# A change to a kernel

A Trainium2 kernel in Tile. Each change is traced through the code before it is run; then its result is given, and at the end why.

## The inputs

From the reference program:

~~~python
D_MODEL = 1024
BATCH = 1
SEQ = 1024
DEPTH = 1
N_META = 16
GRID_W = 64
M_HEADS = 4
M_DV = 256
M_DK = 128
M_INNER = M_HEADS * M_DV
M_CONV = 3
M_CHUNK = 64
NA_HEADS = 8
NA_DH = 64
NA_INNER = NA_HEADS * NA_DH
NA_WIN_H_MAX = 8
NA_WIN_W = 16
NA_SEG_W = NA_WIN_W
NA_REGION_W = 2 * NA_WIN_W
N_BRANCH = 2
D_FF = 4 * D_MODEL
EPS = 1e-6
NEG_LOG_GATE = -1e9
OFF_MX = 0
OFF_MO = OFF_MX + M_INNER
OFF_MG = OFF_MO + M_INNER
OFF_Q = OFF_MG + 4 * M_HEADS
OFF_K = OFF_Q + NA_INNER
OFF_V = OFF_K + NA_INNER
OFF_G = OFF_V + NA_INNER
D_IN_PROJ = OFF_G + N_BRANCH * D_MODEL
kernel_name = "hybrid_mlstm_natten_block"
_first_inputs = setup_inputs
_narrow_inputs = setup_inputs
~~~

The reference program's inputs, by name, type and shape:

~~~text
x: float32 [1, 1024, 1024]
meta_tokens: float32 [16, 1024]
norm1_g: float32 [1024]
w_in: float32 [1024, 5648]
mlstm_conv_w: float32 [3, 1, 1024]
mlstm_conv_b: float32 [1024]
mlstm_wq: float32 [4, 256, 128]
mlstm_wk: float32 [4, 256, 128]
mlstm_gate_b: float32 [4, 4]
mlstm_norm_g: float32 [4, 256]
mlstm_skip: float32 [1024]
na_q_norm_g: float32 [64]
na_k_norm_g: float32 [64]
na_rpb: float32 [8, 15, 31]
na_meta_bias: float32 [8, 16]
w_branch_a: float32 [1024, 1024]
w_branch_b: float32 [512, 1024]
w_out: float32 [1024, 1024]
norm2_g: float32 [1024]
w_ff1: float32 [1024, 4096]
w_ff2: float32 [4096, 1024]
~~~

## The kernel

This version passes the check below. Parts that the changes do not touch are left out, as marked.

~~~python
from collections import deque
from contextlib import ExitStack
import numpy as np
import concourse.bass as bass
import concourse.tile as tile
from concourse import mybir
F32 = mybir.dt.float32
F32R = mybir.dt.float32r
AF = mybir.ActivationFunctionType
OP = mybir.AluOpType
PSUM = bass.MemoryType.PSUM
DRAM = bass.MemoryType.DRAM
D = 1024
S = 1024
NM = 16
L = S + NM
KC = 8
EPS = 1e-6
BIG = 1e30
NB3 = ((0, 256), (256, 384), (640, 400))
NB2 = ((NM, 512), (NM + 512, 512))
REG0 = (0, 8, 24, 32)
NSLOT = 44
FILL = (
# ... lines 25 to 34 left out
GS, GL = 6, 8
KB, FF = 2, 9
D2 = 2
NP_ = 2
AH1, AH2, NE1, NE2, ZH, BULK = 5, 2, 1, 5, 11, 3.0
TCARGS = dict(schedule_with_timeline_sim=True)
C_G1, C_G2, C_CW, C_CB, C_NG, C_SK, C_GQ, C_GK, C_GB, NCOL = 0, 8, 16, 40, 48, 56, 64, 65, 66, 67
K_ID, K_ON, K_CM, NCON = 0, 128, 256, 288
class Filler:
    def __init__(self):
        self.jobs = deque()
        self.done = set()
        self.debt = 0.0
        self.left = 0.0
        self.weight = 0.0
    def add(self, name, gen, cost):
        self.jobs.append((name, gen))
        self.left += cost
    def plan(self, weight):
        self.weight = weight
    def _step(self):
        name, gen = self.jobs[0]
        try:
            c = next(gen)
        except StopIteration:
            self.jobs.popleft()
            self.done.add(name)
            return 0.0
        self.left -= c
        return c
    def fill(self, us):
        self.debt += us
        while self.debt > 0 and self.jobs:
            self.debt -= self._step()
        if not self.jobs:
            self.debt = 0.0
    def share(self, w):
        us = self.left * min(1.0, w / max(self.weight, 1e-9))
        self.weight -= w
        self.fill(us)
    def need(self, name):
        while name not in self.done:
            self._step()
        self.debt = min(self.debt, 0.0)
class Load:
    def __init__(self):
        self.t = {"V": 0.0, "S": 0.0, "G": 0.0, "P": 0.0}
    def add(self, kind, ns):
        if kind == "P":
            self.t["P"] += ns
        else:
            self.t[kind] = max(self.t[kind], self.t["P"]) + ns
    def pick(self, options):
        return min(options, key=lambda o: max(self.t[o[0]], self.t["P"]) + o[1])
class Eng:
    FAST = ("tensor_copy", "tensor_scalar", "memset")
    def __init__(self, eng, kind, load):
        self._e, self._k, self._l = eng, kind, load
    def __getattr__(self, name):
        fn = getattr(self._e, name)
# ... lines 95 to 112 left out
class Weights:
    def __init__(self, nc, slot, raw, ahead, hi, lo):
        self.nc, self.slot, self.raw, self.ahead = nc, slot, raw, ahead
        self.hi, self.lo = hi, lo
        self.srcs = []
        self.raws = {}
        self.parts = {}
        self.n_dma = 0
        self.n_split = 0
    def add(self, src, n):
        self.srcs.append((src, n))
        return len(self.srcs) - 1
    def load_to(self, i):
        while self.n_dma <= min(i, len(self.srcs) - 1):
            src, n = self.srcs[self.n_dma]
            t = self.raw(f"wr{self.n_dma}")
            dst = t[:, 0:n * src.shape[-1]]
            if n > 1:
                dst = dst.rearrange("p (a b) -> p a b", a=n)
            self.nc.sync.dma_start(dst, src)
            self.raws[self.n_dma] = (t, n * src.shape[-1])
            self.n_dma += 1
    def split_to(self, i):
        while self.n_split <= min(i, len(self.srcs) - 1):
            j = self.n_split
            self.load_to(j + self.ahead)
            t, w = self.raws.pop(j)
            h = self.slot(f"wh{j}", F32R)
            l = self.slot(f"wl{j}", F32R)
            self.hi(h[:, 0:w], t[:, 0:w])
            self.lo(l[:, 0:w], t[:, 0:w], h[:, 0:w], 0.5)
            self.parts[j] = (h, l)
            self.n_split += 1
    def get(self, i, ahead=1):
        self.split_to(i + ahead)
        return self.parts.pop(i)
def build(tc, A, taps=None):
    nc = tc.nc
    taps = taps or {}
    load = Load()
    V, SC, GP, PE = (Eng(e, k, load) for e, k in ((nc.vector, "V"), (nc.scalar, "S"), (nc.gpsimd, "G"), (nc.tensor, "P")))
    dma = nc.sync.dma_start
    ctx = ExitStack()
    def tap(name, ap):
        if name in taps:
            dma(taps[name], ap)
    cp = ctx.enter_context(tc.tile_pool(name="const", bufs=1))
    sp = ctx.enter_context(tc.tile_pool(name="slots", bufs=NSLOT))
    psg = ctx.enter_context(tc.tile_pool(name="psg", bufs=2, space=PSUM))
    psx = ctx.enter_context(tc.tile_pool(name="psx", bufs=6, space=PSUM))
    dp = ctx.enter_context(tc.tile_pool(name="scratch", bufs=1, space=DRAM))
    qp = ctx.enter_context(tc.tile_pool(name="tiny", bufs=8))
    def slot(name, dt=F32):
        return sp.tile([128, L], dt, name=name, tag="S")
    def bank(name="x"):
        return psx.tile([128, 512], F32, name=name, tag="x")
    def gbank(name="g"):
        return psg.tile([128, 512], F32, name=name, tag="g")
    def tiny(n=1, name="tn"):
        return qp.tile([128, 8], F32, name=name, tag="tiny")[:, 0:n]
    def free(ap):
        n = 1
        for d in ap.shape[1:]:
            n *= d
        return n
    def copy(out, src, psum=False):
        n = free(out)
        k = load.pick([("V", 65 + n * (1.1 if psum else 0.55)), ("S", 90 + n * 0.85)])[0]
        if k == "V":
            V.tensor_copy(out, src)
        else:
            SC.copy(out, src)
    def either(n, bulk):
        return V if load.pick([("V", 65 + n * 1.15), ("G", (100 + n * 2.3) * bulk)])[0] == "V" else GP
    def rest(out, src, part, bulk=1.0):
        either(free(out), bulk).tensor_sub(out, src, part.bitcast(F32))
    def mm3(out, ah, al, bh, bl, first, last):
        PE.matmul(out, ah, bh, start=first, stop=False)
        PE.matmul(out, ah, bl, start=False, stop=False)
        PE.matmul(out, al, bh, start=False, stop=last)
    cols = cp.tile([128, NCOL], F32, name="cols")
    con = cp.tile([128, NCON], F32, name="con")
# ... lines 195 to 198 left out
    def load_x(t):
        if t == 0:
            dma(xt[0][NM:128, 0:D], A["x"][0:128 - NM, :])
            dma(xt[0][0:NM, 0:D], A["meta"])
        else:
            dma(xt[t][0:rows[t], 0:D], A["x"][t * 128 - NM:t * 128 - NM + rows[t], :])
# ... lines 205 to 211 left out
    ones_r = cp.tile([128, 128], F32R, name="ones_r")
    SC.copy(ones_r, con[:, K_ON:K_ON + 128])
    eps_t = cp.tile([128, 1], F32, name="eps")
    V.memset(eps_t, EPS)
    warm = cp.tile([128, 1], F32, name="warm")
    SC.activation(warm, eps_t, AF.Sqrt)
    def col(i):
        return cols[:, i:i + 1]
    F = Filler()
    W = Weights(nc, slot, slot, 1, copy, rest)
    def wcol(src, c0, kc, width=128):
        return W.add(src[:, c0:c0 + width].rearrange("(k p) c -> p k c", p=128), kc)
    def rstd(out, ss, n, p=128):
        m = ss.shape[-1]
        v = tiny(m, "rv")[0:p]
        a = tiny(m, "ra")[0:p]
        r = tiny(m, "rr")[0:p]
        V.tensor_scalar(v, ss, 1.0 / n, EPS, OP.mult, OP.add)
        SC.activation(a, v, AF.Sqrt)
        V.reciprocal(r, a)
        V.tensor_tensor(a, r, r, OP.mult)
        V.tensor_tensor(a, a, v, OP.mult)
        V.tensor_scalar(a, a, -0.5, 1.5, OP.mult, OP.add)
        V.tensor_tensor(out, r, a, OP.mult)
    w_in = A["w_in"]
    OFF_MO, OFF_MG, OFF_Q, OFF_K, OFF_V, OFF_G = 1024, 2048, 2064, 2576, 3088, 3600
# ... lines 238 to 260 left out
    ss = cp.tile([128, 16], F32, name="ss1")
    rs = cp.tile([128, 16], F32, name="rs1")
    junk = slot("junk")
    def norm1(t):
        p = rows[t]
        x_, s_, r_ = xt[t][0:p, 0:D], ss[0:p, t:t + 1], rs[0:p, t:t + 1]
        SC.activation(junk[0:p, 0:D], x_, AF.Square, accum_out=s_)
        rstd(r_, s_, D, p)
        V.tensor_scalar(x_, x_, r_, None, OP.mult)
    def transpose_group(ts):
        o = slice(ts[0] * 128, ts[-1] * 128 + rows[ts[-1]])
        n = o.stop - o.start
        for k in range(KC):
            pt = bank("pt")
            for t in ts:
                c = t * 128 - o.start
                PE.transpose(pt[:, c:c + rows[t]], xt[t][0:rows[t], k * 128:(k + 1) * 128], ident[0:rows[t], 0:rows[t]])
            g = col(C_G1 + k)
            SC.activation(xh[k][:, o], pt[:, 0:n], AF.Identity, scale=g)
            V.scalar_tensor_tensor(xl[k][:, o], pt[:, 0:n], g, xh[k][:, o].bitcast(F32), OP.mult, OP.subtract)
# ... lines 281 to 292 left out
    for src, dst in ((0, 0), (4, 64), (8, 32), (12, 96)):
        src, dst = slice(src, src + 4), slice(dst, dst + 4)
# ... lines 295 to 297 left out
    def gemm_block(wh, wl, n0, n, ks=KC, act=(xh, xl), off=0):
        ps = gbank()[:, 0:n]
        m = slice(n0 - off, n0 - off + n)
        for k in range(ks):
            c = slice(k * 128, (k + 1) * 128)
            mm3(ps, wh[:, c], wl[:, c], act[0][k][:, m], act[1][k][:, m], k == 0, k == ks - 1)
            yield 3 * n * 0.000422
        return ps
    def gemm_in(wi, blocks, evac, ks=KC, act=(xh, xl), off=0, ahead=1):
        wh, wl = W.get(wi, ahead)
        for b, (n0, n) in enumerate(blocks):
            ps = yield from gemm_block(wh, wl, n0, n, ks, act, off)
            evac(b, n0, n, ps)
    def run(gen):
        while True:
            try:
                next(gen)
            except StopIteration as e:
                return e.value
    xm = {}
    def job_xm(j):
        xm[j] = slot(f"xm{j}")
        yield from gemm_in(w_mx[j], NB3, lambda b, n0, n, ps: copy(xm[j][:, n0:n0 + n], ps, True))
    tmo = {}
    def job_mo(j):
        tmo[j] = slot(f"tmo{j}")
        yield from gemm_in(w_mo[j], NB2, lambda b, n0, n, ps: SC.activation(
            tmo[j][:, n0 - NM:n0 - NM + n], ps, AF.Tanh, scale=0.5))
    msp = ExitStack()
    mp = msp.enter_context(tc.tile_pool(name="m", bufs=2))
    masks = mp.tile([128, 256], F32, name="masks", bufs=1)
    R = 36
# ... lines 330 to 337 left out
        ts = ((2, 3, 4), (5, 6, 7, 8), ())[b]
# ... lines 339 to 349 left out
    tm = mp.tile([128, 8, 4, 2, 4], F32, name="tm", bufs=1)
    kam = mp.tile([NM, 4], F32, name="kam", bufs=1)
    decb = mp.tile([128, 8, 8], F32, name="decb", bufs=1)
    rowd = dp.tile([8, S], F32, name="rowd")
    decd = dp.tile([8, 8], F32, name="decd")
    yad = dp.tile([8, 128, S], F32, name="yad")
    def gate_math():
# ... lines 357 to 359 left out
        ch = lambda t, p=slice(0, R): t[p, NM:L].rearrange("p (c t) -> p c t", t=128)
# ... lines 361 to 379 left out
        sc = mp.tile([R, 4, 8], F32, name="gsc", bufs=1)
# ... lines 381 to 396 left out
        dm = mp.tile([R, 1], F32, name="dm", bufs=1)
# ... lines 398 to 417 left out
    LI, WI, KA, GI = 0, 1, 2, 3
    def conv(u, e):
        j = 2 * u + e
        x_, c_ = xm[j], slot(f"xc{j}")
        SC.activation(c_, x_, AF.Identity, scale=col(C_CW + 8 + j), bias=col(C_CB + j))
        V.scalar_tensor_tensor(c_[:, 1:L], x_[:, 0:L - 1], col(C_CW + j), c_[:, 1:L], OP.mult, OP.add)
        V.scalar_tensor_tensor(c_[:, 0:L - 1], x_[:, 1:L], col(C_CW + 16 + j), c_[:, 0:L - 1], OP.mult, OP.add)
        t_ = slot(f"xt{j}")
        SC.activation(t_, c_, AF.Tanh, scale=0.5)
        V.scalar_tensor_tensor(c_, t_, 1.0, c_, OP.add, OP.mult)
        sx[j] = c_
    def conv_split(u, e):
        j = 2 * u + e
        h_, l_ = slot(f"xch{j}", F32R), slot(f"xcl{j}", F32R)
        copy(h_, sx[j])
        rest(l_, sx[j], h_)
        xcs[u, e] = h_, l_
    va = lambda t: t.rearrange("p (c e) -> p c e", c=4)
    xcs = {}
    def head_a(u, after_conv=lambda: None):
        wr = mp.tile([128, 4, 128], F32, name="wqkr", tag="wqkr", bufs=1)
# ... lines 439 to 447 left out
        wqk = mp.tile([128, 1024], F32R, name="wqk", tag="wqk", bufs=1)
# ... lines 449 to 453 left out
        vm = mp.tile([NM, 2, 260], F32R, name="vmm", tag="vmm", bufs=1)
# ... lines 455 to 495 left out
    def head_b(u, xc, wv, vh, vl, vm, qk_):
        qh, ql, kf = qk_
        kh, kl = slot(f"kh{u}", F32R), slot(f"kl{u}", F32R)
# ... lines 499 to 506 left out
        kt = mp.tile([128, 1024], F32, name="kt", tag="kt", bufs=1)
# ... lines 508 to 515 left out
        kmh = mp.tile([NM, 128], F32R, name="kmh", tag="kmh", bufs=1)
        kml = mp.tile([NM, 128], F32R, name="kml", tag="kml", bufs=1)
# ... lines 518 to 545 left out
        def kw(d, c):
            h_ = mp.tile([128, 128], F32R, name="kwh", tag=f"kwh{d}")
            l_ = mp.tile([128, 128], F32R, name="kwl", tag=f"kwl{d}")
            s = tm[:, c, KA, d, u:u + 1]
            src = kt[:, c * 128:(c + 1) * 128]
            SC.activation(h_, src, AF.Copy, scale=s)
            V.scalar_tensor_tensor(l_, src, s, h_.bitcast(F32), OP.mult, OP.subtract)
            return h_, l_
        def state(d, cprev, ps, c):
            c_ = mp.tile([128, 260], F32, name="C", tag=f"C{d}")
            if cprev is None:
                V.tensor_copy(c_[:, 0:258], ps[:, 0:258])
            else:
                V.scalar_tensor_tensor(c_[:, 0:258], cprev[:, 0:258], decb[:, d * 4 + u, c:c + 1], ps[:, 0:258],
                                       OP.mult, OP.add)
            h_ = mp.tile([128, 260], F32R, name="Ch", tag=f"Ch{d}")
            l_ = mp.tile([128, 260], F32R, name="Cl", tag=f"Cl{d}")
            copy(h_[:, 0:258], c_[:, 0:258])
            rest(l_[:, 0:258], c_[:, 0:258], h_[:, 0:258], 1.0)
            return c_, h_, l_
# ... lines 566 to 569 left out
        C = [state(0, None, pu, 0), None]
        kws = [kw(0, 0), kw(1, 7)]
        seen = [False] * 8
        ssh = mp.tile([128, 8], F32, name="ssh", tag="ssh")
        rsh = mp.tile([128, 8], F32, name="rsh", tag="rsh")
        def finish(cs):
            for c in cs:
                jk = mp.tile([128, 256], F32, name="jk", tag="jk", bufs=1)
                SC.activation(jk, hv[c // 4][:, c % 4], AF.Square, accum_out=ssh[:, c:c + 1])
            for c in (cs[0], cs[2]):
                rstd(rsh[:, c:c + 2], ssh[:, c:c + 2], 256)
            for c in cs:
                V.tensor_scalar(hv[c // 4][:, c % 4], hv[c // 4][:, c % 4], rsh[:, c:c + 1], None, OP.mult)
        def finish2(cs):
            for e in range(2):
                j = 2 * u + e
                pt = bank("pt")
                for i, c in enumerate(cs):
                    PE.transpose(pt[:, i * 128:(i + 1) * 128], hv[c // 4][:, c % 4, e * 128:(e + 1) * 128], ident)
                for i in (0, 2):
                    n0 = cs[i] * 128
                    o = ya[j][:, n0:n0 + 256]
                    V.scalar_tensor_tensor(o, pt[:, i * 128:i * 128 + 256], col(C_NG + j), o, OP.mult, OP.add)
                    V.scalar_tensor_tensor(o, tmo[j][:, n0:n0 + 256], 1.0, o, OP.add, OP.mult)
        for i in range(8):
# ... lines 595 to 619 left out
            for d in range(2):
                n_ = mp.tile([128, 258], F32, name="nn", tag=f"nn{d}")
# ... lines 622 to 664 left out
        def end():
            finish2((0, 1, 6, 7))
            for j in (2 * u, 2 * u + 1):
                dma(yad[j], ya[j])
                tap(f"ya{j}", ya.pop(j))
        return end
    rpbd = dp.tile([4, 16, 8, 480], F32, name="rpbd")
    mbias = cp.tile([128, 8, NM], F32, name="mbias")
# ... lines 673 to 685 left out
    NAT = {}
    def job_na(u):
        qf = slot(f"nqf{u}")
        yield from gemm_in(w_q[u], NB2, lambda b, n0, n, ps: copy(qf[:, n0 - NM:n0 - NM + n], ps, True),
                           ahead=1)
        kf = slot(f"nkf{u}")
        yield from gemm_in(w_k[u], NB3, lambda b, n0, n, ps: copy(kf[:, n0:n0 + n], ps, True),
                           ahead=1)
        NAT[u] = (qf, kf)
    def split_v(ps, out):
        src = ps.rearrange("p (b h c) -> p b h c", h=2, c=64)
        out = out.rearrange("p (b e c) -> p b e c", e=4, c=64)
        hi = out[:, :, 0:4:3, :]
        copy(hi, src, True)
        V.tensor_sub(out[:, :, 1:3, :], src, hi.bitcast(F32))
# ... lines 701 to 719 left out
        SC.activation(sk, sk, AF.Ln, scale=1.0 / 64, bias=eps_t)
        GP.tensor_copy(sq[:, S:L], sk[:, 0:NM])
        SC.activation(sq, sq, AF.Exp, scale=-0.5)
        SC.activation(sk, sk, AF.Exp, scale=-0.5)
        for _ in range(6):
# ... lines 725 to 728 left out
        for h_ in range(2):
# ... lines 730 to 748 left out
    LOC, MET = (NM, 0), (0, 384)
    tiles = [(u, s_, h_) for u in range(4) for s_ in range(4) for h_ in range(2)]
    vreg, smat, pts, vmeta, kreg = {}, {}, {}, {}, {}
    def s0(i):
        u, s_, h_ = tiles[i]
        qs, k2, kl, vf = NAT[u]
        if h_ == 0:
            kreg[u, s_] = NP.tile([128, 2, 544], F32R, name="kreg", tag="kreg", bufs=KB)
# ... lines 757 to 783 left out
    def s1(i):
        P = PT_[i % NP_]
# ... lines 786 to 800 left out
    def s2(i):
        u, s_, h_ = tiles[i]
        vf = NAT[u][-1]
        if i % 8 == 0:
            vt = NP.tile([128, 128], F32, name="vt")
# ... lines 806 to 810 left out
            vm = NP.tile([128, 256], F32R, name="vm", tag="vm", bufs=2)
# ... lines 812 to 814 left out
        if h_ == 0:
# ... lines 816 to 820 left out
            v_ = NP.tile([128, 1024], F32R, name="vreg", tag="vreg", bufs=2)
            split_v(pv, v_)
            vreg[u, s_] = v_
        P = PT_[i % NP_]
# ... lines 825 to 836 left out
    def two(t, c, d):
        return t[:, 0:1024].rearrange("p (b q) -> p b q", q=128)[:, c:c + d + 1:d, :]
    def s3(i):
        u, s_, h_ = tiles[i]
# ... lines 841 to 858 left out
        lo_ = NP.tile([128, 256], F32, name="plo", tag="plo", bufs=2)
# ... lines 860 to 866 left out
    GE = 16 * 0.65
    GX = 24 * 1040 * 0.000422
    gated = dp.tile([8, 128, S], F32, name="gated")
    ga = {}
    def job_gb(j):
        g_ = slot(f"gb{j}")
        yield from gemm_in(w_gb[j], NB2, lambda b, n0, n, ps: SC.activation(
            g_[:, n0 - NM:n0 - NM + n], ps, AF.Tanh, scale=0.5))
        dma(gated[j], g_[:, 0:S])
    def job_ga(j):
        def ev(b, n0, n, ps):
            if j % 2 == 0:
                ga[j // 2, b] = slot(f"ga{j}{b}")
            SC.activation(ga[j // 2, b][:, (j % 2) * 512:(j % 2) * 512 + 512], ps, AF.Tanh, scale=0.5)
        yield from gemm_in(w_ga[j], NB2, ev)
# ... lines 882 to 914 left out
    NP = nsp.enter_context(tc.tile_pool(name="nap", bufs=1))
    KR = NP.tile([128, 2, 544], F32R, name="kr")
    GP.memset(KR[64:128, 0].bitcast(F32), 0.0)
    GP.memset(KR[0:64, 1].bitcast(F32), 0.0)
    BT = [NP.tile([128, 2, 400], F32, name=f"bt{i}") for i in range(2)]
    PT_ = [NP.tile([128, 2, 528], F32, name=f"P{i}") for i in range(NP_)]
# ... lines 921 to 925 left out
    for i in range(n + D2 + 1):
# ... lines 927 to 935 left out
        if i < n:
            s1(i)
        F.share(1)
        if 0 <= i - D2 - 1 < n:
# ... lines 940 to 948 left out
    LP = ctx.enter_context(tc.tile_pool(name="late", bufs=1))
    W.raw = lambda name: LP.tile([128, 1024], F32, name=name, tag="wr", bufs=3)
    W.ahead = 2
    def late(name, dt=F32):
        return LP.tile([128, 1024], dt, name=name, tag="r", bufs=7)
    share_gp = [1.0]
    def lo(e):
        return slice(e * 512, e * 512 + 512)
    def sub(out, a, b):
        either(free(out), share_gp[0]).tensor_sub(out, a, b)
    def add(out, a, b):
        either(free(out), share_gp[0]).tensor_add(out, a, b)
    def hilo(src, name):
        h_, l_ = slot(name + "h", F32R), slot(name + "l", F32R)
        SC.copy(h_[:, 0:S], src[:, 0:S])
        rest(l_[:, 0:S], src[:, 0:S], h_[:, 0:S], share_gp[0])
        return h_, l_
    gbd = dp.tile([4, 2, 128, 1024], F32, name="gbd")
    ybs = []
    for j in range(8):
        if f"ga{j}" not in F.done:
            F.add(f"ga{j}", job_ga(j), GE)
    for u in range(4):
        F.fill(12)
        ybs.append(hilo(yb[u], f"yb{u}"))
    while F.jobs:
        F.fill(12)
    gb = {}
    def load_gb(p):
        for h_ in range(2):
            gb[p, h_] = slot(f"gbq{p}{h_}")
            dma(gb[p, h_][:, 0:1024].rearrange("p (e t) -> p e t", e=2),
                gated[2 * p:2 * p + 2, :, h_ * 512:h_ * 512 + 512].rearrange("e p t -> p e t"))
    def ev_b(j):
        def ev(b, n0, n, ps):
            o = gb[j // 2, b][:, lo(j % 2)]
            V.scalar_tensor_tensor(o, o, 1.0, ps, OP.add, OP.mult)
            if j % 2 == 1:
                dma(gbd[j // 2, b], gb.pop((j // 2, b))[:, 0:1024])
        return ev
    ASIDE = {1: "A11", 2: "A12", 3: "S4", 4: "A22", 5: "S1", 6: "S2", 7: "S3"}
    def s_parts(q, z, name):
        s1 = [slot(f"{name}s1{i}") for i in range(2)]
        for i in range(2):
            add(s1[i][:, 0:S], q[1, i][:, 0:S], q[1, 2 + i][:, 0:S])
            z["S1", i] = hilo(s1[i], f"{name}s1{i}")
        yield
        for i in range(2):
            a11, a21 = q[0, i], q[1, i]
            sub(a21[:, 0:S], a11[:, 0:S], a21[:, 0:S])
            sub(a11[:, 0:S], s1[i][:, 0:S], a11[:, 0:S])
            z["S2", i] = hilo(a11, f"{name}s2{i}")
        yield
        for i in range(2):
            z["S3", i] = hilo(q[1, i], f"{name}s3{i}")
        yield
        for i in range(2):
            z["A22", i] = hilo(q[1, 2 + i], f"{name}a22{i}")
        yield
        for i in range(2):
            sub(q[0, 2 + i][:, 0:S], q[0, 2 + i][:, 0:S], q[0, i][:, 0:S])
            z["S4", i] = hilo(q[0, 2 + i], f"{name}s4{i}")
        yield
    LATE_C = (("w10", 1), ("w10", 2), ("w11", 1))
    class Cols:
        def __init__(self, name, src, z, out, raw_slot):
            self.name, self.src, self.z, self.out, self.raw_slot = name, src, z, out, raw_slot
            self.r, self.c, self.t = {}, {}, {}
            self.gen = self.parts()
        def raw(self, e):
            if e not in self.r:
                n = f"{self.name}r{e}"
                t = slot(n) if self.raw_slot else LP.tile([128, 1024], F32, name=n, tag="wr", bufs=3)
                dma(t[:, 0:1024].rearrange("p (k c) -> p k c", k=8),
                    self.src[:, e * 128:e * 128 + 128].rearrange("(k p) c -> p k c", p=128))
                self.r[e] = t
            return self.r[e]
        def part(self, i, src):
            c = late("c", F32R) if (self.name, i) in LATE_C else slot(f"{self.name}c{i}", F32R)
            SC.copy(c[:, 0:512], src)
            rest(c[:, 512:1024], src, c[:, 0:512], share_gp[0])
            self.c[i] = c
        def parts(self):
            e = self.raw(0)
            b11, b21 = e[:, 0:512], e[:, 512:1024]
            self.part(1, b11)
            yield
            self.part(2, b21)
            yield
            o = self.raw(1)
            b12, b22 = o[:, 0:512], o[:, 512:1024]
            tt = late("tt")
            t1, t2 = tt[:, 0:512], tt[:, 512:1024]
            sub(t1, b12, b11)
            sub(t2, b22, t1)
            self.part(6, t2)
            yield
            sub(b12, b22, b12)
            self.part(7, b12)
            yield
            self.part(5, t1)
            yield
            sub(b21, b21, t2)
            self.part(4, b21)
            yield
            self.part(3, b22)
            self.r = None
            yield
        def prep(self, i, q):
            while i not in self.c:
                next(self.gen)
        def spare(self):
            if "sp" not in self.t:
                self.t["sp"] = late("sp")
            return self.t["sp"]
        def mul(self, i, q):
            ps = gbank("pf") if i in (1,2) else bank("pf")
            c = self.c.pop(i)
            for k in range(4):
                h_, l_ = self.z[ASIDE[i], k // 2]
                m = lo(k % 2)
                mm3(ps, c[:, k * 128:(k + 1) * 128], c[:, 512 + k * 128:512 + (k + 1) * 128], h_[:, m], l_[:, m],
                    k == 0, k == 3)
            t = self.t
            if i == 1:
                pu = late("pu")
                t["p1"], t["u2"] = pu[:, 0:512], pu[:, 512:1024]
                SC.copy(t["p1"], ps)
# ... lines 1077 to 1088 left out
            else:
                self.out(0, 1, ps, t["u2"])
    class Rows:
        def __init__(self, name, quarters, out):
            self.name, self.quarters, self.out = name, quarters, out
            self.q, self.z, self.w = {}, {}, {}
            self.gen = {}
        def load(self, q):
            if q not in self.q:
                self.q[q] = self.quarters(q)
        def part(self, q, i, a, b):
            self.z[q, i] = hilo(a, f"{self.name}z{q}{i}")
            self.w[q, i] = hilo(b, f"{self.name}w{q}{i}")
        def parts(self, q):
            self.load(q)
            c = slice(0, 1024)
            (a11, a12, a21, a22), (b11, b12, b21, b22) = [[t[:, c] for t in x] for x in self.q[q]]
            self.q[q] = None
            self.part(q, 1, a11, b11)
            yield
            self.part(q, 2, a12, b21)
            yield
            s1, t1 = late("s1")[:, c], late("t1")[:, c]
            add(s1, a21, a22)
            sub(t1, b12, b11)
            sub(a21, a11, a21)
            sub(a11, s1, a11)
            sub(a12, a12, a11)
            sub(b11, b22, t1)
            sub(b12, b22, b12)
            sub(b21, b21, b11)
            for i, a, b in ((6, a11, b11), (7, a21, b12), (5, s1, t1), (4, a22, b21), (3, a12, b22)):
                self.part(q, i, a, b)
                yield
        def prep(self, i, q):
            if q not in self.gen:
                self.gen[q] = self.parts(q)
            while (q, i) not in self.z:
                next(self.gen[q])
        def mul(self, i, q):
            if q == 0:
                self.ps = [bank("pf") for _ in range(4)]
            z, w = self.z.pop((q, i)), self.w.pop((q, i))
            for t in range(4):
                for a in range(2):
                    m = slice(a * 512 + t * 128, a * 512 + t * 128 + 128)
                    mm3(self.ps[t], z[0][:, m], z[1][:, m], w[0][:, lo(a)], w[1][:, lo(a)],
                        q == 0 and a == 0, q == 1 and a == 1)
            if q == 1:
                for t in range(4):
                    self.out(i, t, self.ps[t])
    seq, before, after, ready = [], {}, {}, {}
    done = 0
    def ensure(n, now):
        nonlocal done
        while done <= min(n, len(seq) - 1) and ready.get(done, 0) <= now:
            o, i, q = seq[done]
            o.prep(i, q)
            done += 1
    za = {}
    yq = {}
    def load_ya(h_):
        for i in range(4):
            yq[h_, i] = slot(f"yq{h_}{i}")
            dma(yq[h_, i][:, 0:1024].rearrange("p (e t) -> p e t", e=2),
                yad[2 * i:2 * i + 2, :, h_ * 512:h_ * 512 + 512].rearrange("e p t -> p e t"))
    def out_a(p):
        def out(h_, e, ps, addend):
            g, b = ga[p, h_][:, lo(e)], gb[p, h_][:, lo(e)]
            c = cols_a[p].spare()[:, 512:1024]
            V.tensor_add(c, ps, addend)
            V.scalar_tensor_tensor(g, g, 1.0, c, OP.add, OP.mult)
            V.scalar_tensor_tensor(g, b, 2.0, g, OP.mult, OP.add)
        return out
    cols_a = [Cols(f"wa{p}", A["w_a"][:, p * 256:p * 256 + 256], za, out_a(p), False) for p in range(4)]
    sy = s_parts(yq, za, "y")
    NBS = ((0, 512), (512, 512))
    load_gb(0)
    for j in range(8):
        if j == 7:
            cols_a[0].prep(2, 0)
        if j % 2 == 0 and j < 6:
            load_gb(j // 2 + 1)
# ... lines 1172 to 1174 left out
        if j in (3, 4):
            for i in (0, 1):
                za["A11" if j == 3 else "A12", i] = hilo(yq[0, 2 * (j - 3) + i], f"ya{j}{i}")
        if j >= 5:
            next(sy)
    ybs = None
    for _ in sy:
        pass
    zs = {}
    zf = {}
    zz = {}
    hx = []
    oa = {}
    h2d = dp.tile([S, D], F32, name="h2d")
    def norm2(t):
        zs[t] = late("jk2") if t % 4 < 2 else slot("jk2")
        SC.activation(zs[t][:, 0:D], hx[t][:, 0:D], AF.Square, accum_out=ss[:, t:t + 1])
        rstd(rs[:, t:t + 1], ss[:, t:t + 1], D)
        V.tensor_scalar(zs[t][:, 0:D], hx[t][:, 0:D], rs[:, t:t + 1], None, OP.mult)
    def zt(h_, ks):
        for k in ks:
            pt = bank("pt")
            for i in range(4):
                PE.transpose(pt[:, i * 128:(i + 1) * 128], zs[h_ * 4 + i][:, k * 128:(k + 1) * 128], ident)
            if k % 2 == 0:
                zf[h_, k // 2] = slot(f"zf{h_}{k}")
            o = zf[h_, k // 2][:, lo(k % 2)]
            if load.pick([("V", 65 + 512 * 1.1), ("S", 90 + 512 * 0.85)])[0] == "V":
                V.tensor_scalar(o, pt, col(C_G2 + k), None, OP.mult)
            else:
                SC.activation(o, pt, AF.Copy, scale=col(C_G2 + k))
    def out_quarters(q):
        a = [ga[p, h_] for p, h_ in ((q, 0), (2 + q, 0), (q, 1), (2 + q, 1))]
        b = []
        for kh in range(2):
            for ch in range(2):
                t = slot(f"wo{q}{kh}{ch}")
                r0 = kh * 512 + q * 256
                dma(t[:, 0:1024].rearrange("p (a c) -> p a c", a=2),
                    A["w_out"][r0:r0 + 256, ch * 512:ch * 512 + 512].rearrange("(a p) c -> p a c", p=128))
                b.append(t)
        return a, b
    def load_x2(t):
        x_ = slot(f"hx{t}")
        dma(x_[:, 0:D], A["x"][t * 128:(t + 1) * 128, :])
        hx.append(x_)
    def out_o(i, t, ps):
        if t == 0 and i in (1, 6):
            oa[i] = [slot(f"oa{i}{n}") for n in range(2)]
        x = lambda j: oa[j][t // 2][:, lo(t % 2)]
        h11, h12 = hx[t][:, 0:512], hx[t][:, 512:1024]
        if i in (5, 7, 4):
            h21, h22 = hx[4 + t][:, 0:512], hx[4 + t][:, 512:1024]
        def acc(o, a):
            V.scalar_tensor_tensor(o, ps, 0.25, a, OP.mult, OP.add)
        if i == 1:
            SC.activation(x(1), ps, AF.Copy, scale=0.25)
            acc(h11, h11)
        elif i == 2:
            acc(h11, h11)
        elif i == 6:
            acc(x(6), x(1))
            add(h12, h12, x(6))
        elif i == 5:
            acc(h12, h12)
            acc(h22, h22)
        elif i == 3:
            acc(h12, h12)
            finish_h(t)
        elif i == 7:
            acc(x(6), x(6))
            add(h21, h21, x(6))
            add(h22, h22, x(6))
        else:
            acc(h21, h21)
            finish_h(4 + t)
    def finish_h(t):
        dma(h2d[t * 128:(t + 1) * 128, :], hx[t][:, 0:D])
        norm2(t)
    out_p = Rows("po", out_quarters, out_o)
    z2d = dp.tile([16, 2, 128, 1024], F32, name="z2d")
    def out_1(p):
        zq, cnt = {}, [0, 0]
        def out(h_, e, ps, addend):
            if h_ not in zq:
                zq[h_] = slot(f"zq{p}{h_}")
            o = zq[h_][:, lo(e)]
            V.tensor_add(o, ps, addend)
            V.scalar_tensor_tensor(o, o, 0.0, o, OP.max, OP.mult)
            cnt[h_] += 1
            if cnt[h_] == 2:
                dma(z2d[p, h_], zq.pop(h_)[:, 0:1024])
        return out
    cols_1 = [Cols(f"w1{p}", A["w_ff1"][:, p * 256:p * 256 + 256], zz, out_1(p), p < 3) for p in range(16)]
    acc, HQ = {}, {2: (0, 0), 3: (0, 1), 4: (1, 0), 5: (1, 1)}
    NG = 4
    def quarters2(g):
        def get(q):
            a, b = [], []
            c = 2 * g + q
            for h_ in range(2):
                for kh in range(2):
                    t = slot(f"zr{c}{kh}{h_}")
                    dma(t[:, 0:1024], z2d[2 * c + kh, h_])
                    a.append(t)
            for kh in range(2):
                for ch in range(2):
                    t = slot(f"w2r{c}{kh}{ch}")
                    r0 = (4 * c + 2 * kh) * 128
                    dma(t[:, 0:1024].rearrange("p (a c) -> p a c", a=2),
                        A["w_ff2"][r0:r0 + 256, ch * 512:ch * 512 + 512].rearrange("(a p) c -> p a c", p=128))
                    b.append(t)
            return a, b
        return get
    def load_h2(name, i):
        h_, ch = HQ[i]
        ts = []
        for n in range(2):
            t = slot(f"{name}{n}")
            r0 = h_ * 512 + n * 256
            dma(t[:, 0:1024].rearrange("p (a c) -> p a c", a=2),
                h2d[r0:r0 + 256, ch * 512:ch * 512 + 512].rearrange("(a p) c -> p a c", p=128))
            ts.append(t)
        return ts
    def out_2(g):
        def out(i, t, ps):
            if g == 0 and t == 0:
                acc[i] = load_h2(f"acc{i}", i) if i in (2, 3, 4) else [slot(f"acc{i}{n}") for n in range(2)]
            if g == NG - 1 and i == 1 and t == 0:
                acc["h"] = load_h2("hq", 5)
            x = lambda j: acc[j][t // 2][:, lo(t % 2)]
            if g == 0 and i not in (2, 3, 4):
                SC.copy(x(i), ps)
            else:
                V.tensor_add(x(i), x(i), ps)
            if g < NG - 1:
                return
            if i == 2:
                add(x(2), x(2), x(1))
            elif i == 6:
                add(x(6), x(6), x(1))
            elif i == 7:
                add(x(7), x(7), x(6))
                add(x(4), x(4), x(7))
            elif i == 5:
                add(x(3), x(3), x(6))
                add(x(3), x(3), x(5))
                add(x(5), x(5), x(7))
                add(x(5), x(5), x("h"))
            if i in HQ:
                h_, ch = HQ[i]
                r0 = h_ * 512 + t * 128
                dma(A["out"][r0:r0 + 128, ch * 512:ch * 512 + 512], x(i))
        return out
    rows_2 = [Rows(f"f{g}", quarters2(g), out_2(g)) for g in range(NG)]
    def group(objs, early):
        for o in objs[:early]:
            seq.extend([(o, 1, 0), (o, 2, 0)])
        for o in objs[:early]:
            seq.extend([(o, i, 0) for i in (6, 7, 5)+(3,4)])
        for o in objs[early:]:
            seq.extend([(o, i, 0) for i in (1, 6, 2, 7, 5)+(3,4)])
    def hook(d, n, fn):
        d.setdefault(n, []).append(fn)
    group(cols_a, NE1)
    n_o = len(seq)
    seq += [(out_p, i, q) for i in (1, 2, 6, 5, 3, 7, 4) for q in range(2)]
    n_1 = len(seq)
    group(cols_1, NE2)
    n_2 = len(seq)
    seq += [(o, i, q) for o in rows_2 for i in (1, 2, 6, 7, 5, 4, 3) for q in range(2)]
    for p in range(4):
        n = next(k for k, x in enumerate(seq) if x[0] is cols_a[p])
        hook(before, max(n - 3, 0), lambda p=p: load_gba(p))
        hook(before, n, lambda p=p: (cols_a[p].raw(0), cols_a[p].raw(1)))
    def load_gba(p):
        for h_ in range(2):
            gb[p, h_] = slot(f"gba{p}{h_}")
            dma(gb[p, h_][:, 0:1024], gbd[p, h_])
    for k in range(n_o, n_o + 14):
        ready[k] = n_o - 0 if k < n_o + 3 else n_o
    for t in range(4):
        hook(before, n_o - 7 + t, lambda t=t: load_x2(t))
        hook(before, n_o + 2 + t, lambda t=t: load_x2(t + 4))
    ready[n_1] = n_o + 11
    def z_half(k0):
        zt(0, range(k0, k0 + 4))
        for i in range(2):
            zz["A11" if k0 == 0 else "A12", i] = hilo(zf[0, k0 // 2 + i], f"za{k0}{i}")
    hook(before, n_o + ZH, lambda: z_half(0))
    hook(before, n_o + ZH + 1, lambda: z_half(4))
    for p in range(NE2):
        hook(before, n_o + 9 + p, lambda p=p: cols_1[p].raw(0))
    hook(before, n_1 - 0, lambda: ensure(n_1 + 2 * NE2 - 1, n_1))
    hook(before, n_1, lambda: zt(1, range(8)))
    sz = s_parts(zf, zz, "z")
    for k in range(NE2):
        hook(before, n_1 + 2 * k + 3, lambda: next(sz))
    for p in range(16):
        n = next(k for k, x in enumerate(seq) if x[0] is cols_1[p] and x[1] == (6 if p < NE2 else 1))
        hook(before, n - 7 if p >= NE2 else max(n - 5, n_1 + 2 * NE2), lambda p=p: (cols_1[p].raw(0), cols_1[p].raw(1)))
    for g in range(1, NG):
        for q in range(2):
            hook(before, n_2 + 14 * g - 5 + 3 * q, lambda g=g, q=q: rows_2[g].load(q))
    for n, (o, i, q) in enumerate(seq):
        for fn in before.get(n, ()):
            fn()
        share_gp[0] = BULK if n >= n_1 + 2 * NE2 + 14 else 1.5 if n<n_o else 1.5 if n<n_1 else 1.0
        ah = AH2 if n >= n_2 or n_o <= n < n_1 - 6 else AH1
        if n_1 <= n < n_1 + 2 * NE2:
            ah = n_1 + 2 * NE2 - 1 - n
        ensure(n + ah, n)
        o.mul(i, q)
    ctx.close()
def layout(inp):
    f = lambda n: np.ascontiguousarray(np.asarray(inp[n]))
    out = {}
    out["x"] = f("x").reshape(S, D)
    out["meta"] = f("meta_tokens")
    out["w_in"] = f("w_in")
    out["w_a"] = f("w_branch_a")
    out["w_b"] = f("w_branch_b")
    out["w_out"] = f("w_out")
    out["w_ff1"] = f("w_ff1")
    out["w_ff2"] = f("w_ff2")
    out["wq"] = f("mlstm_wq")
    out["wk"] = f("mlstm_wk")
    out["mbias"] = f("na_meta_bias")
    cols = np.zeros((128, NCOL), np.float32)
    pk = lambda a: a.reshape(-1, 128).T
    cols[:, C_G1:C_G1 + 8] = pk(f("norm1_g"))
    cols[:, C_G2:C_G2 + 8] = pk(f("norm2_g"))
    cols[:, C_CW:C_CW + 24] = pk(f("mlstm_conv_w").reshape(3 * 1024))
    cols[:, C_CB:C_CB + 8] = pk(f("mlstm_conv_b"))
    cols[:, C_NG:C_NG + 8] = pk(f("mlstm_norm_g").reshape(1024))
    cols[:, C_SK:C_SK + 8] = pk(f("mlstm_skip"))
    cols[:, C_GQ] = np.tile(f("na_q_norm_g"), 2)
    cols[:, C_GK] = np.tile(f("na_k_norm_g"), 2)
    gb = f("mlstm_gate_b")
    for i, p in enumerate((0, 64, 32, 96)):
        cols[p:p + 4, C_GB] = gb[i]
    out["cols"] = cols
    con = np.zeros((128, NCON), np.float32)
    con[:, K_ID:K_ID + 128] = np.eye(128, dtype=np.float32)
    con[0:64, K_ON:K_ON + 64] = 1.0
    con[64:128, K_ON + 64:K_ON + 128] = 1.0
# ... lines 1421 to 1433 left out
def kernel(**inputs):
    import concourse.bacc as bacc
    from concourse.bass_utils import run_bass_kernel_spmd
    arrays = layout(inputs)
    nc = bacc.Bacc("TRN2", target_bir_lowering=False, num_devices=1, dynamic_dma_scratch_size=1024)
    aps = {n: nc.dram_tensor(n, a.shape, mybir.dt.from_np(a.dtype), kind="ExternalInput").ap()
           for n, a in arrays.items()}
    aps["out"] = nc.dram_tensor("out", (S, D), F32, kind="ExternalOutput").ap()
    with tile.TileContext(nc, **TCARGS) as tc:
        build(tc, aps)
    r = run_bass_kernel_spmd(nc, [arrays], core_ids=[0])
    return np.asarray(r.results[0]["out"]).reshape(1, S, D)
~~~

## The check

Each version is built for the chip and then run in the instruction-level simulator with its race detector on. The run must end, and the outputs must be finite and agree with the reference within bounds. A version can fail by a data race, a semaphore race, a deadlock, NaN or inf, wrong values, a read of memory that it has not written, or a refusal by the build. The simulator fills memory that was never written with NaN and refuses most reads of bytes that still belong to an earlier tile. Tile gives a tile its slot at its first write; tiles of one tag take their slots in the order in which the code first writes them, while other ready work may be reordered; a deadlock over slots is found when the kernel is built. The race detector takes semaphore waits and drains, with what follows from them, as order. Queue order serves between TensorE's matmuls and transposes, except in the row-tile case below; on another engine it does not order a compute instruction's write after an earlier compute instruction's read, whatever the distance. It also counts as data races, when nothing orders them, two engines on one PSUM bank and 32-partition quadrant, reads included; two matmuls from different row tiles of one tiling mode into one bank and quadrant; and two Pool instructions in which different Q7 cores both read or both write the same 16 partitions, the cores being counted from each operand's start partition. A wait on an engine's compute instruction covers its earlier compute instructions. Most reads of SBUF or PSUM bytes last written under another tensor's name are refused, padding included.

## Change 1, to the kernel above

~~~diff
--- before.py
+++ after.py
@@ -36,7 +36,7 @@
 KB, FF = 2, 9
 D2 = 2
 NP_ = 2
-AH1, AH2, NE1, NE2, ZH, BULK = 5, 2, 1, 5, 11, 3.0
+AH1, AH2, AH3, NE1, NE2, NT2, ZH, BULK = 5, 2, 4, 1, 5, 2, 11, 3.0
 TCARGS = dict(schedule_with_timeline_sim=True)
 C_G1, C_G2, C_CW, C_CB, C_NG, C_SK, C_GQ, C_GK, C_GB, NCOL = 0, 8, 16, 40, 48, 56, 64, 65, 66, 67
 K_ID, K_ON, K_CM, NCON = 0, 128, 256, 288
@@ -951,6 +951,8 @@
     W.ahead = 2
     def late(name, dt=F32):
         return LP.tile([128, 1024], dt, name=name, tag="r", bufs=7)
+    def raw_late(name):
+        return LP.tile([128, 1024], F32, name=name, tag="wr", bufs=3)
     share_gp = [1.0]
     def lo(e):
         return slice(e * 512, e * 512 + 512)
@@ -1019,8 +1021,7 @@
             if e not in self.r:
                 n = f"{self.name}r{e}"
                 t = slot(n) if self.raw_slot else LP.tile([128, 1024], F32, name=n, tag="wr", bufs=3)
-                dma(t[:, 0:1024].rearrange("p (k c) -> p k c", k=8),
-                    self.src[:, e * 128:e * 128 + 128].rearrange("(k p) c -> p k c", p=128))
+                dma(t[:, 0:1024], self.src[e])
                 self.r[e] = t
             return self.r[e]
         def part(self, i, src):
@@ -1089,26 +1090,35 @@
             else:
                 self.out(0, 1, ps, t["u2"])
     class Rows:
-        def __init__(self, name, quarters, out):
-            self.name, self.quarters, self.out = name, quarters, out
+        def __init__(self, name, quarters, out, tmp):
+            self.name, self.quarters, self.out, self.tmp = name, quarters, out, tmp
             self.q, self.z, self.w = {}, {}, {}
             self.gen = {}
         def load(self, q):
             if q not in self.q:
                 self.q[q] = self.quarters(q)
-        def part(self, q, i, a, b):
-            self.z[q, i] = hilo(a, f"{self.name}z{q}{i}")
-            self.w[q, i] = hilo(b, f"{self.name}w{q}{i}")
+        def part(self, q, i, a, b, da=None, db=None):
+            self.z[q, i] = self.split(a, da, f"{self.name}z{q}{i}")
+            self.w[q, i] = self.split(b, db, f"{self.name}w{q}{i}")
+        def split(self, t, src, name):
+            if src is None:
+                return hilo(t, name)
+            h_, l_ = slot(name + "h", F32R), slot(name + "l", F32R)
+            SC.copy(h_[:, 0:S], t)
+            SC.activation(l_[:, 0:S], h_[:, 0:S].bitcast(F32), AF.Copy, scale=-1.0)
+            nc.gpsimd.dma_start(l_[:, 0:S], src, accum_op=OP.add)
+            return h_, l_
         def parts(self, q):
             self.load(q)
             c = slice(0, 1024)
-            (a11, a12, a21, a22), (b11, b12, b21, b22) = [[t[:, c] for t in x] for x in self.q[q]]
+            (a11, a12, a21, a22), (b11, b12, b21, b22) = [[t[:, c] for t, _ in x] for x in self.q[q]]
+            (_, _, _, d22), (_, _, e21, e22) = [[src for _, src in x] for x in self.q[q]]
             self.q[q] = None
             self.part(q, 1, a11, b11)
             yield
-            self.part(q, 2, a12, b21)
+            self.part(q, 2, a12, b21, None, e21)
             yield
-            s1, t1 = late("s1")[:, c], late("t1")[:, c]
+            s1, t1 = self.tmp("s1")[:, c], self.tmp("t1")[:, c]
             add(s1, a21, a22)
             sub(t1, b12, b11)
             sub(a21, a11, a21)
@@ -1117,8 +1127,10 @@
             sub(b11, b22, t1)
             sub(b12, b22, b12)
             sub(b21, b21, b11)
-            for i, a, b in ((6, a11, b11), (7, a21, b12), (5, s1, t1), (4, a22, b21), (3, a12, b22)):
-                self.part(q, i, a, b)
+            n = None
+            for i, a, b, da, db in ((6, a11, b11, n, n), (7, a21, b12, n, n), (5, s1, t1, n, n), (4, a22, b21, d22, n),
+                                    (3, a12, b22, n, e22)):
+                self.part(q, i, a, b, da, db)
                 yield
         def prep(self, i, q):
             if q not in self.gen:
@@ -1160,7 +1172,7 @@
             V.scalar_tensor_tensor(g, g, 1.0, c, OP.add, OP.mult)
             V.scalar_tensor_tensor(g, b, 2.0, g, OP.mult, OP.add)
         return out
-    cols_a = [Cols(f"wa{p}", A["w_a"][:, p * 256:p * 256 + 256], za, out_a(p), False) for p in range(4)]
+    cols_a = [Cols(f"wa{p}", A["w_a"][2 * p:2 * p + 2], za, out_a(p), False) for p in range(4)]
     sy = s_parts(yq, za, "y")
     NBS = ((0, 512), (512, 512))
     load_gb(0)
@@ -1204,15 +1216,13 @@
             else:
                 SC.activation(o, pt, AF.Copy, scale=col(C_G2 + k))
     def out_quarters(q):
-        a = [ga[p, h_] for p, h_ in ((q, 0), (2 + q, 0), (q, 1), (2 + q, 1))]
+        a = [(ga[p, h_], None) for p, h_ in ((q, 0), (2 + q, 0), (q, 1), (2 + q, 1))]
         b = []
         for kh in range(2):
             for ch in range(2):
                 t = slot(f"wo{q}{kh}{ch}")
-                r0 = kh * 512 + q * 256
-                dma(t[:, 0:1024].rearrange("p (a c) -> p a c", a=2),
-                    A["w_out"][r0:r0 + 256, ch * 512:ch * 512 + 512].rearrange("(a p) c -> p a c", p=128))
-                b.append(t)
+                dma(t[:, 0:1024], A["w_out"][kh * 2 + q, ch])
+                b.append((t, None))
         return a, b
     def load_x2(t):
         x_ = slot(f"hx{t}")
@@ -1251,7 +1261,7 @@
     def finish_h(t):
         dma(h2d[t * 128:(t + 1) * 128, :], hx[t][:, 0:D])
         norm2(t)
-    out_p = Rows("po", out_quarters, out_o)
+    out_p = Rows("po", out_quarters, out_o, late)
     z2d = dp.tile([16, 2, 128, 1024], F32, name="z2d")
     def out_1(p):
         zq, cnt = {}, [0, 0]
@@ -1265,7 +1275,7 @@
             if cnt[h_] == 2:
                 dma(z2d[p, h_], zq.pop(h_)[:, 0:1024])
         return out
-    cols_1 = [Cols(f"w1{p}", A["w_ff1"][:, p * 256:p * 256 + 256], zz, out_1(p), p < 3) for p in range(16)]
+    cols_1 = [Cols(f"w1{p}", A["w_ff1"][2 * p:2 * p + 2], zz, out_1(p), p < 3) for p in range(16)]
     acc, HQ = {}, {2: (0, 0), 3: (0, 1), 4: (1, 0), 5: (1, 1)}
     NG = 4
     def quarters2(g):
@@ -1275,33 +1285,33 @@
             for h_ in range(2):
                 for kh in range(2):
                     t = slot(f"zr{c}{kh}{h_}")
-                    dma(t[:, 0:1024], z2d[2 * c + kh, h_])
-                    a.append(t)
+                    src = z2d[2 * c + kh, h_]
+                    dma(t[:, 0:1024], src)
+                    a.append((t, src))
             for kh in range(2):
                 for ch in range(2):
                     t = slot(f"w2r{c}{kh}{ch}")
-                    r0 = (4 * c + 2 * kh) * 128
-                    dma(t[:, 0:1024].rearrange("p (a c) -> p a c", a=2),
-                        A["w_ff2"][r0:r0 + 256, ch * 512:ch * 512 + 512].rearrange("(a p) c -> p a c", p=128))
-                    b.append(t)
+                    src = A["w_ff2"][2 * c + kh, ch]
+                    dma(t[:, 0:1024], src)
+                    b.append((t, src))
             return a, b
         return get
-    def load_h2(name, i):
+    def load_h2(ts, i):
         h_, ch = HQ[i]
-        ts = []
-        for n in range(2):
-            t = slot(f"{name}{n}")
+        for n, t in enumerate(ts):
             r0 = h_ * 512 + n * 256
             dma(t[:, 0:1024].rearrange("p (a c) -> p a c", a=2),
                 h2d[r0:r0 + 256, ch * 512:ch * 512 + 512].rearrange("(a p) c -> p a c", p=128))
-            ts.append(t)
         return ts
     def out_2(g):
         def out(i, t, ps):
             if g == 0 and t == 0:
-                acc[i] = load_h2(f"acc{i}", i) if i in (2, 3, 4) else [slot(f"acc{i}{n}") for n in range(2)]
+                new = {2: (slot, slot), 3: (slot, slot), 4: (raw_late, raw_late), 5: (late, raw_late)}.get(i, (late, late))
+                acc[i] = [fn(f"acc{i}{n}") for n, fn in enumerate(new)]
+                if i in (2, 3, 4):
+                    load_h2(acc[i], i)
             if g == NG - 1 and i == 1 and t == 0:
-                acc["h"] = load_h2("hq", 5)
+                acc["h"] = load_h2([slot(f"hq{n}") for n in range(2)], 5)
             x = lambda j: acc[j][t // 2][:, lo(t % 2)]
             if g == 0 and i not in (2, 3, 4):
                 SC.copy(x(i), ps)
@@ -1326,7 +1336,7 @@
                 r0 = h_ * 512 + t * 128
                 dma(A["out"][r0:r0 + 128, ch * 512:ch * 512 + 512], x(i))
         return out
-    rows_2 = [Rows(f"f{g}", quarters2(g), out_2(g)) for g in range(NG)]
+    rows_2 = [Rows(f"f{g}", quarters2(g), out_2(g), slot) for g in range(NG)]
     def group(objs, early):
         for o in objs[:early]:
             seq.extend([(o, 1, 0), (o, 2, 0)])
@@ -1340,7 +1350,8 @@
     n_o = len(seq)
     seq += [(out_p, i, q) for i in (1, 2, 6, 5, 3, 7, 4) for q in range(2)]
     n_1 = len(seq)
-    group(cols_1, NE2)
+    group(cols_1[:-NT2], NE2)
+    seq += [(o, i, 0) for i in (1, 6, 2, 7, 5, 3, 4) for o in cols_1[-NT2:]]
     n_2 = len(seq)
     seq += [(o, i, q) for o in rows_2 for i in (1, 2, 6, 7, 5, 4, 3) for q in range(2)]
     for p in range(4):
@@ -1375,12 +1386,14 @@
         hook(before, n - 7 if p >= NE2 else max(n - 5, n_1 + 2 * NE2), lambda p=p: (cols_1[p].raw(0), cols_1[p].raw(1)))
     for g in range(1, NG):
         for q in range(2):
-            hook(before, n_2 + 14 * g - 5 + 3 * q, lambda g=g, q=q: rows_2[g].load(q))
+            hook(before, n_2 + 14 * g - 7 + 3 * q, lambda g=g, q=q: rows_2[g].load(q))
+    for q in range(2):
+        hook(before, n_2 - 10 + 5 * q, lambda q=q: rows_2[0].load(q))
     for n, (o, i, q) in enumerate(seq):
         for fn in before.get(n, ()):
             fn()
-        share_gp[0] = BULK if n >= n_1 + 2 * NE2 + 14 else 1.5 if n<n_o else 1.5 if n<n_1 else 1.0
-        ah = AH2 if n >= n_2 or n_o <= n < n_1 - 6 else AH1
+        share_gp[0] = 1e6 if n >= n_2 - 8 else BULK if n >= n_1 + 2 * NE2 + 14 else 1.5 if n < n_1 else 1.0
+        ah = AH3 if n >= n_2 else AH2 if n_o <= n < n_1 - 6 else AH1
         if n_1 <= n < n_1 + 2 * NE2:
             ah = n_1 + 2 * NE2 - 1 - n
         ensure(n + ah, n)
@@ -1392,11 +1405,15 @@
     out["x"] = f("x").reshape(S, D)
     out["meta"] = f("meta_tokens")
     out["w_in"] = f("w_in")
-    out["w_a"] = f("w_branch_a")
+    blk = lambda w, n: np.ascontiguousarray(
+        w.reshape(w.shape[0] // 128, 128, -1, n).transpose(2, 1, 0, 3)).reshape(-1, 128, w.shape[0] // 128 * n)
+    qtr = lambda w: np.ascontiguousarray(
+        w.reshape(-1, 2, 128, 2, 512).transpose(0, 3, 2, 1, 4)).reshape(-1, 2, 128, 1024)
+    out["w_a"] = blk(f("w_branch_a"), 128)
     out["w_b"] = f("w_branch_b")
-    out["w_out"] = f("w_out")
-    out["w_ff1"] = f("w_ff1")
-    out["w_ff2"] = f("w_ff2")
+    out["w_out"] = qtr(f("w_out"))
+    out["w_ff1"] = blk(f("w_ff1"), 128)
+    out["w_ff2"] = qtr(f("w_ff2"))
     out["wq"] = f("mlstm_wq")
     out["wk"] = f("mlstm_wk")
     out["mbias"] = f("na_meta_bias")
~~~

### Trace

1. The hunks, in order.
- Constants: adds `AH3=4` and `NT2=2`.
- `raw_late`: tag `"wr"`, bufs=3, shared with `W.raw` and `Cols.raw`.
- `Cols.raw`: the DMA source becomes `self.src[e]`, a [128,1024] block.
- `Rows`: gains `tmp` and `split`. With a source, `split` writes `l_ = -h_` on ScalarE, then issues an accumulating Pool DMA. `parts` unpacks (tile, source) pairs.
- `cols_a`, `cols_1`, `out_quarters`, `quarters2`: use the new weight layouts and return pairs.
- `load_h2` and `out_2`: the `acc` tiles move partly to tags `"r"` and `"wr"`.
- `rows_2`: uses `slot` for temporaries.
- `seq`: the last two `cols_1` objects are interleaved step by step.
- Hooks: `rows_2` loads come earlier, plus two for g=0.
- `share_gp` and look-ahead are altered.
- `layout`: `blk` and `qtr` repack four weights.

2. Layout values. `blk(w,128)` reshapes to (k, p, block, c) and transposes to (block, p, k, c), so `src[e]` holds [p, k*128+c] for column block e. The old DMA `"(k p) c -> p k c"` gave the same. `w_a[2*p:2*p+2]` selects columns p*256 to p*256+255. For `qtr`, rows split as (r, a, p) and columns as (ch, c), giving [r, ch, p, a, c]. For `w_out`, r = kh*2+q starts at row kh*512+q*256, as before. For `w_ff2`, r = 2c+kh starts at row (2c+kh)*256 = (4c+2kh)*128, as before. Values agree.

3. `split`. Does each source still equal its tile when used? In `quarters2`, list `a` runs (h0,kh0), (h0,kh1), (h1,kh0), (h1,kh1), so the fourth pair is a22 with its own `z2d` block. `add(s1, a21, a22)` only reads a22. b21 is used with `e21` in part 2, before `sub(b21, b21, b11)`. b22 is only read before part 3. All three sources match. For `out_p` every source is None, so `hilo` runs.

4. Engine legality of `nc.gpsimd.dma_start(l_, src, accum_op=OP.add)`. The Trainium skill's DMA page ties both accumulate and cast to SWDGE, the GpSimd queue, and says a float32r destination always casts; this issue engine satisfies both. The same page warns that nothing holds the bytes between the accumulate's read and write. Here the only earlier writer of `l_` is the ScalarE activation, on a Tile-tracked tile, and the matmuls that read it depend on the DMA. That closes for ordering; how Tile lowers a cast combined with an accumulate is not decided by printed lines.

5. `rows_2[0].load(q)` at n_2-10 and n_2-5. It reads `z2d[0..1]` for q=0 and `z2d[2..3]` for q=1. Those are written by `cols_1[0..3]`, which lie in the early group, long before. For g=3, q=1 the load reads `z2d[14]` and `z2d[15]`, at n_2+42-4, after n_2. No read precedes its writer in code.

6. `acc` space. Tag `"r"`: acc[1], acc[6], acc[7] take two each and acc[5] one, total 7 of 7. Tag `"wr"`: acc[4] takes two and acc[5] one, total 3 of 3. `rows_2` temporaries moved to `slot`, so after n_2 no further `"r"` tile is requested. The counts fit exactly, provided the `Cols` objects have released theirs.

7. Those earlier `"wr"` users now need a run by hand. `cols_1[14]` and `[15]` have `raw_slot` False (p<3 only), so each takes two `"wr"` tiles: r0 (b11, b21) and r1 (b12, b22). Their first entries in `seq` are n_2-14 and n_2-13, so the hook `n - 7` requests 14r0, 14r1 at n_2-21 and 15r0, 15r1 at n_2-20. That is four tiles on three slots. Is 14r0 or 14r1 released before 15r1 is needed?

8. The tail order is `for i in (1, 6, 2, 7, 5, 3, 4) for o in cols_1[-NT2:]`: (14,1), (15,1), (14,6), (15,6), (14,2), (15,2), (14,7), (15,7), (14,5), (15,5), (14,3), (15,3), (14,4), (15,4). `ensure` walks `done` in that order whatever the look-ahead. `parts` yields 1, 2, 6, 7, 5, 4, 3. So the tiles are written in code as: 14c1; 15c1; 14c2, 14c6; 15c2, 15c6; 14c7; 15c7; 14c5; 15c5; 14c4, 14c3; then 15c4, 15c3. `LATE_C` names only w10 and w11, so all of these are `slot(...)` tiles, tag `"S"`.

9. Slots. With 13r0, 13r1 still held, 14r0 takes the third slot; 14r1 and 15r0 take 13's when `cols_1[13]` finishes its parts. 15r1 must then wait for 14r0 or 14r1. 14r0 is last read in part 4 (`sub(b21, b21, t2)`, `self.part(4, b21)`); 14r1 in `self.part(3, b22)`. Both write 14c4 and 14c3, late in the `"S"` order.

10. Does anything let 14's parts 4 and 3 run ahead? 15c6 is written from `t2`, which comes from `sub(t1, b12, b11)` and `sub(t2, b22, t1)`, both reading 15r1. 15c6 precedes 14c7, 14c5, 14c4 and 14c3 in first-write order under tag `"S"`, and tiles of one tag take slots in that order. So 15r1 waits for 14r0, 14r0 for the copy into 14c4, 14c4 for 15c6, and 15c6 for 15r1. The cycle is closed; free `"S"` slots among the 44 do not break it.

11. Cross-check against the early group, which has the same tile size. `cols_1[3]` and `[4]` also need four `"wr"` tiles. There the second phase is `for o in objs[:early]` on the outside, so `cols_1[3]` emits all of parts 6, 7, 5, 4, 3 before `cols_1[4]` touches its r1. 4r1 therefore waits on writes that precede its consumer, and no cycle forms. In the old tail `cols_1[14]` likewise finished every part before `cols_1[15]` began. The inner loop over objects removes that property.

12. Left-out lines: part of `Cols.mul` (1077 to 1088) and `layout`'s end are unseen. Neither holds the raw tiles: these are read only in `parts`, which is printed whole.

13. Weighing: the layout, sources and accumulator counts hold. The interleaved tail needs four raw tiles from three slots, and the slot-ordering cycle does not depend on timing. The forecast is a deadlock over slots, met when the kernel is built, ahead of any question of values or of the accumulating DMA.

Verdict before the run: it deadlocks (chance of passing: 8 in 100).

### Result

The version deadlocked.

~~~text
DeadlockException: Deadlock detected!
Tile w115r1_12846 (needed by I-12847, InstDMACopy from kernel.py::1024) is waiting for a slot of tag 'wr' of pool 'late' (bufs=3); all of that tag's slots are held by w114r0_12818, w114r1_12820, w115r0_12844.
Tile pf_13054 (needed by I-13055, InstMatmult from kernel.py::111) is waiting for a slot of tag 'g' of pool 'psg' (bufs=2); all of that tag's slots are held by pf_12966, pf_12985.
If the tiles on a line above must be live at the same time, raise bufs= for their tag or give some of them another tag.
  line 1459, in kernel: with tile.TileContext(nc, **TCARGS) as tc:
~~~

## Trying a fix

Steps 7 to 10 found this: `w115r1` asks for a fourth `"wr"` slot of 3 while `w114r0`, `w114r1` and `w115r0` hold them. The `"g"` line, held by `pf_12966` and `pf_12985`, is likely downstream. The repair moves `cols_1[15]`'s raw tiles to tag `"S"`, keeping the interleave.

~~~diff
--- before.py
+++ after.py
@@ -1276,5 +1276,5 @@
                 dma(z2d[p, h_], zq.pop(h_)[:, 0:1024])
         return out
-    cols_1 = [Cols(f"w1{p}", A["w_ff1"][2 * p:2 * p + 2], zz, out_1(p), p < 3) for p in range(16)]
+    cols_1 = [Cols(f"w1{p}", A["w_ff1"][2 * p:2 * p + 2], zz, out_1(p), p < 3 or p == 15) for p in range(16)]
     acc, HQ = {}, {2: (0, 0), 3: (0, 1), 4: (1, 0), 5: (1, 1)}
     NG = 4
~~~

`cols_1[14]` then needs two `"wr"` slots and 15 none, so 15c6 no longer waits for 14c4. Two `"S"` tiles are added from n_2-20 until 15's parts end at n_2-8. Counted in code order, that stretch peaks near 40 of 44: 28 for `zz`, up to 8 parts, the two raw tiles and outputs. The later peak, about 43 near n_2-1, comes after both are released. What remains is the accumulating Pool DMA into F32R, which the deadlock had kept from being run. Chance of passing: 70 in 100.

The patched version passed the check.

The run confirms that the cycle is gone and that the accumulating DMA into F32R is accepted; the patched version was not run on a chip. The patch cures the fault and adds no explicit wait; the two raw tiles now take their places in the first-write order of tag `"S"`. It gives up two spare `"S"` slots for part of the tail. The peaks of 40 and 43 are counts which the pass does not prove. `p == 15` takes the raw tiles of one object only off tag `"wr"`, so an `NT2` above 2 needs a new count.

## Why change 1 failed

Tiles of one tag take their slots in first-write order, as the check's text says, and a slot comes back only after its tile's last use. A holder whose release stands, in another tag's order, behind a write that needs the waiting tile therefore never lets go if no other slot of the waiting tile's tag can come free. Before the change `group(cols_1, NE2)` protected these lines, since each late object finished its parts before the next one's began.

On a chip. The build stops while the instructions are being ordered, so no program exists and nothing reaches a chip.

The trace in hindsight. Steps 7 to 10 decided it, and their recount holds: the hooks at n_2-21 and n_2-20 and the part order 1, 2, 6, 7, 5, 4, 3. Step 10 followed the `"S"` order only. The `"r"` order likely explains the second line of the message: the last object's `late("tt")` comes, in code order, before the `late("pu")` tiles that evacuate the first two products of the tail.

Step 4 left open how the casting accumulate DMA is lowered. The patched version keeps that DMA and passes, so the check accepts it. Step 12 set the left-out lines of `mul` aside without resting on them.

To carry over. When a change interleaves objects that each keep several raw tiles of one tag, count the tiles of all objects live at once against `bufs`, and check whether a holder's release lies, in first-write order, behind a write that needs the missing tile.
